# A change to a kernel

A Trainium2 kernel in raw Bass. Each change is traced through the code before it is run; then its result is given, and at the end why.

## The inputs

From the reference program:

~~~python
D_MODEL = 1024
BATCH = 1
SEQ = 512
DEPTH = 2
MLSTM_HEADS = 4
MLSTM_DH = 64
MLSTM_CHUNK = 64
CONV_K = 4
HGRN_HEADS = 4
HGRN_DK = 64
HGRN_DV = 64
HGRN_CHUNK = 32
SWA_Q_HEADS = 8
SWA_KV_HEADS = 2
SWA_DH = 64
WINDOW = 128
ROPE_THETA = 500000.0
ROT_DIM = SWA_DH // 4
D_FF = 4 * D_MODEL
PLE_DIM = 256
EPS = 1e-6
MLSTM_W = MLSTM_HEADS * MLSTM_DH
HGRN_KW = HGRN_HEADS * HGRN_DK
HGRN_VW = HGRN_HEADS * HGRN_DV
SWA_QW = SWA_Q_HEADS * SWA_DH
SWA_KVW = SWA_KV_HEADS * SWA_DH
MIX_W = MLSTM_W + HGRN_VW + SWA_QW
IN_SPLITS = (MLSTM_W, MLSTM_W, MLSTM_W, MLSTM_W, MLSTM_HEADS, MLSTM_HEADS,
             HGRN_KW, HGRN_KW, HGRN_VW, HGRN_VW, SWA_QW, SWA_KVW, SWA_KVW)
IN_W = 4 * MLSTM_W + 2 * MLSTM_HEADS + 2 * HGRN_KW + 2 * HGRN_VW + SWA_QW + 2 * SWA_KVW
N_MEM = 256
HEAD_DIM = 64
ROT_DIM_2 = HEAD_DIM // 4
NEG_INF = -1e30
N_MIXERS = 3
A_HEADS = D_MODEL // HEAD_DIM
A_WIDTH = A_HEADS * HEAD_DIM
A_PATTERNS = ((128, 1), (512, 4), (2048, 16))
A_BLOCK = 64
def setup_inputs(seed=0):
    out = dict(first_inputs(seed))
    for name, value in second_inputs(seed + 1).items():
        if name != "x":
            out[name + "_2"] = value
    return out
def setup_inputs(seed=0):
    import zlib
    import numpy as np
    out = dict(_drawn_inputs(seed))
    spreads = {}
    factors = {'mlstm_conv_b': 6.901,
     'mlstm_norm_g': 3.26,
     'hgrn_lb_logits': 8.0,
     'hgrn_norm_g': 3.203,
     'swa_q_norm_g': 8.0,
     'swa_k_norm_g': 8.0,
     'swa_sinks': 47.648,
     'ple_norm_g': 7.457,
     'ple_post_norm_g': 2.795,
     'b_lam_q1_2': 64.0,
     'b_lam_k1_2': 64.0,
     'b_lam_q2_2': 200.0,
     'b_lam_k2_2': 8.0,
     'b_sub_g_2': 15.405,
     'mix_pre_g_2': 2.777,
     'mix_post_g_2': 3.032,
     'mem_pre_g_2': 3.566,
     'mem_post_g_2': 3.25,
     'ffn_post_g_2': 3.587}
    for name, (base, spread) in spreads.items():
        noise = np.random.default_rng([zlib.crc32(name.encode()), seed]).standard_normal(out[name].shape)
        drawn = base * np.exp(spread * noise) if base else spread * noise
        out[name] = jnp.asarray(drawn.astype(out[name].dtype))
    for name, factor in factors.items():
        out[name] = (out[name] * factor).astype(out[name].dtype)
    return out
~~~

## The kernel

This version passes the check below. Parts that the changes do not touch are left out, as marked.

~~~python
from contextlib import ExitStack
import numpy as np
import concourse.bass as bass
from concourse import mybir
F32 = mybir.dt.float32
F32R = mybir.dt.float32r
I32 = mybir.dt.int32
U8 = mybir.dt.uint8
ALU = mybir.AluOpType
ACT = mybir.ActivationFunctionType
P = 128
S = 512
ST = S // P
D = 1024
DT = D // P
MEM = 256
FF1 = 4096
FF2 = 2816
PLE = 256
LAYERS = 2
EPS = 1e-6
# ... lines 22 to 27 stand in the diff
def win_columns():
    r = lambda a, n: list(range(a, a + n))
    cols = r(_O["mi"], 4) + [-1] * 28 + r(_O["mf"], 4) + [-1] * 92
    cols += r(_O["mq"], 256) + r(_O["mk"], 256) + r(_O["mv"], 256)
    cols += r(_O["hf"], 256) + r(_O["hq"], 256) + r(_O["hi"], 256)
# ... lines 33 to 37 left out
T_GATE, T_MQ, T_MK, T_MV, T_HF, T_HQ, T_HI, T_SV, T_SK, T_SQ, T_MO, T_HG = 0, 1, 3, 5, 7, 9, 11, 13, 14, 15, 19, 21
WIN_T = 23
_VECS = [("in_g", 8, 2), ("b_in", WIN_T, 2), ("mlp_g", 8, 2), ("ple_g", 8, 2), ("post_g", 8, 2),
         ("conv_w", 16, 2), ("conv_b", 4, 2), ("m_g", 2, 2), ("h_g", 2, 2), ("q_g", 1, 2), ("k_g", 1, 2),
         ("f_b", 1, 2), ("lb_logit", 2, 2), ("sinks", 8, 2),
         ("mix_pre", 8, 2), ("mix_post", 8, 2), ("mem_pre", 8, 2), ("mem_kv", 8, 2), ("mem_post", 8, 2),
# ... lines 44 to 67 left out
_TWO_PI = 2 * np.pi
C1 = 6.28125
C2 = float(np.round((_TWO_PI - C1) * 2 ** 20) / 2 ** 20)
C3 = float(np.float32(_TWO_PI - C1 - C2))
MAGIC = 1.5 * 2.0 ** 23
def constants():
    i = np.arange(P)
    rot = np.zeros((P, P), np.float32)
    for base in (0, 64):
        for d in range(8):
            rot[base + d + 8, base + d] = -1.0
            rot[base + d, base + d + 8] = 1.0
    heads = np.zeros((20, 1280), np.float32)
    heads[np.arange(1280) // 64, np.arange(1280)] = 1.0
    halves = np.zeros((P, 38), np.float32)
    halves[:64, 18] = halves[64:, 19] = 1.0
    unit8 = np.zeros((P, 15), np.float32)
    unit8[:, 7] = 1.0
    q, k = np.arange(P)[:, None], np.arange(2 * P)[None, :]
    band = np.where((k > q) & (k <= q + P), 0.0, -BIG).astype(np.float32)
    delta = np.arange(P)[:, None] - (np.arange(896)[None, :] - 384)
    count = (abs(delta) <= 64) * 1 + ((delta % 4 == 0) & (abs(delta) <= 256)) + ((delta % 16 == 0) & (abs(delta) <= 1024))
    dilated = np.where(count > 0, np.log(np.maximum(count, 1)), -BIG).astype(np.float32)
    level = np.zeros((8, P, P), np.float32)
    for j in range(7):
        w = 2 ** j
        s_, l_ = i[:, None], i[None, :]
# ... lines 95 to 101 stand in the diff
    def __init__(self, eng):
        self.eng, self.n, self.reg, self.per = eng, {}, None, {}
        self.unit = self.next = self.groups = self.squares = 0
        self.per_units = 0
    def count(self, sem, more=1):
        n = self.n[sem.name] = self.n.get(sem.name, 0) + more
        per = self.per.get(sem.name, 0) if self.reg is not None else 0
        return self.reg * per + n if per else n
# ... lines 110 to 138 left out
def build(nc, dram, out):
    ctx = ExitStack()
    with ctx:
        sem = lambda name: ctx.enter_context(nc.semaphore(name))
        top = [(nc.sbuf_base + 63) // 64 * 64]
        def place(name, shape, dt=F32, at=None):
            size = int(np.prod(shape[1:])) * (1 if dt == U8 else 4)
            if at is None:
                at, top[0] = top[0], top[0] + (size + 63) // 64 * 64
            return nc.alloc_sbuf_tensor_at(name, shape, dt, offset=at)
# ... lines 149 to 151 left out
        KB = 1024
        x = place("x", [P, DT, S])
        at_a, at_b = region(32 * KB), region(32 * KB)
        a_op = (place("a_hi", [P, DT, S], F32R, at_a), place("a_lo", [P, DT, S], F32R, at_a + 16 * KB))
        b_op = (place("b_hi", [P, DT, S], F32R, at_b), place("b_lo", [P, DT, S], F32R, at_b + 16 * KB))
        w_hi = place("w_hi", [P, SLOTS, KU * P], F32R)
        at_w = region(SLOTS * KU * P * 4)
        w_raw = place("w_raw", [P, SLOTS, KU * P], F32, at_w)
        w_lo = place("w_lo", [P, SLOTS, KU * P], F32R, at_w)
        at_y = top[0]
        y = place("y", [P, 24, S])
        p_hi, p_lo = place("p_hi", [P, 2, S], F32R, at_y), place("p_lo", [P, 2, S], F32R, at_y + 4 * KB)
        at_o, at_v = region(16 * KB), region(16 * KB)
        o = place("o", [P, DT, S], F32, at_o)
        v = place("v", [P, ST, D], F32, at_v)
        sq = place("sq", [P, 2, S], F32, at_o)
        sq_sum = place("sq_sum", [P, S], F32, at_o + 4 * KB)
        root = place("root", [P, S], F32, at_o + 6 * KB)
# ... lines 170 to 178 stand in the diff
        der = place("der", [P, 64])
        r_x = place("r_x", [P, S])
        r_mem = place("r_mem", [P, MEM])
        cos_t, sin_t = place("cos_t", [P, S]), place("sin_t", [P, S])
        m_col, g_r, neg_b = place("m_col", [P, 16]), place("g_r", [P, 72]), place("neg_b", [P, 4])
# ... lines 184 to 188 left out
        sinks_n = place("sinks_n", [P, 8 * LAYERS])
        root_cols = der[:, 58:62]
        assert top[0] <= nc.sbuf_usable_end, (top[0], nc.sbuf_usable_end)
        def in_a(name, shape, kb, dt=F32):
            return place(name, shape, dt, at_a + int(kb * KB))
        def in_b(name, shape, kb, dt=F32):
            return place(name, shape, dt, at_b + int(kb * KB))
        pos_i = (in_b("pos_i", [P, S], 0, I32), place("pos_i2", [P, S], I32, at_y + 8 * KB))
        ang = (in_b("ang", [P, 3, S], 2), place("ang2", [P, 3, S], F32, at_y + 10 * KB))
# ... lines 198 to 204 left out
        h_d = inner("h_d", [P, 4, ST, P], 20)
# ... lines 206 to 212 left out
        m_row = y[:, T_MO:T_MO + 4, :]
# ... lines 214 to 225 left out
        bank = [ctx.enter_context(nc.psum_tensor(f"bank{i}", [P, S], F32)) for i in range(8)]
        SUM_BANK, X_SUM_BANK = 2, 5
        G_BANK = (0, 1, 3, 4)
        W_BANK, F_S, F_T, F_O, F_R = (0, 1), (2, 3), (4, 5), 6, 7
# ... lines 230 to 234 left out
        w_landed = [sem(f"w_landed{i}") for i in range(SLOTS)]
        w_hi_ready, w_lo_ready, unit_done, bank_free = sem("w_hi_ready"), sem("w_lo_ready"), sem("unit_done"), sem("bank_free")
# ... lines 237 to 239 left out
        sq_ready, sq_added, sum_ready, root_ready, recip_ready = (
            sem("sq_ready"), sem("sq_added"), sem("sum_ready"), sem("root_ready"), sem("recip_ready"))
        y_squared, x_squared, r_spread = sem("y_squared"), sem("x_squared"), sem("r_spread")
# ... lines 243 to 272 left out
        f_out, f_taken, f_rot, f_sin, f_cos, f_roped, f_valued, f_v_ready = (
            sem("f_out"), sem("f_taken"), sem("f_rot"), sem("f_sin"), sem("f_cos"), sem("f_roped"),
            sem("f_valued"), sem("f_v_ready"))
        def col(name, layer=0, k=0):
            base, width = VCOL[name]
            return vec[:, base + layer * width + k:base + layer * width + k + 1]
        def operands(stack, layer):
            return (b_op, a_op) if stack == 1 and layer == 1 else (a_op, b_op)
# ... lines 281 to 284 left out
        def qs(q):
            return slice(q * P, (q + 1) * P)
        def half_of(t, e):
            return t[64 * e:64 * e + 64]
        OUT_ORDER = (0, 1, 4, 6, 5, 7, 2, 3)
        def score_banks(l, s):
            first = (WIN_T + 82) * l
# ... lines 292 to 297 stand in the diff
        def bank_in(first, u):
            if u - first < 4:
                return unit_bank(u)
            return 5 if u - first == 4 else W_BANK[(u - first) % 2]
        def keys(q):
# ... lines 303 to 310 left out
        def _(sp):
# ... lines 312 to 318 left out
            def load_rest():
                sp.dma_start(small[:, :], dram["c_small"]).then_inc(loaded, 16)
# ... lines 321 to 323 left out
            for u, (at, kt) in enumerate(STREAM):
                if u >= SLOTS:
                    sp.wait_ge(unit_done, u - SLOTS + 1)
                if kt:
                    sp.dma_start(w_raw[:, u % SLOTS, 0:kt * P], dram["weights"][at, :, 0:kt * P]).then_inc(w_landed[u % SLOTS], 16)
                else:
                    sp.dma_start(w_raw[:, u % SLOTS, :].rearrange("p (n c) -> p n c", n=4),
                                 dram["weights"][at:at + 4, :, 0:2 * P].rearrange("n p c -> p n c")).then_inc(w_landed[u % SLOTS], 16)
# ... lines 332 to 343 left out
        def _(pe):
            c = Counts(pe)
            mm = pe.matmul
            def unit(op, kt=8, cols=S, ready=None):
                u = c.unit
                pe.wait_ge(w_lo_ready, c.by_unit(u + 1))
                if c.begun(u - 3):
                    pe.wait_ge(bank_free, c.by_unit(u - 3))
                for k in range(kt):
                    if ready is not None:
                        pe.wait_ge(ready, c.count(ready))
# ... lines 355 to 365 left out
            def pair(op, ready, cols=S, at=(None, None), behind=None):
                u = c.unit
                pe.wait_ge(w_lo_ready, u + 2)
                if at[0] is not None and u > 0:
                    pe.wait_ge(bank_free, u)
                elif u - 2 > 0:
                    pe.wait_ge(bank_free, u - 2)
                for k in range(8):
                    pe.wait_ge(ready, c.count(ready))
# ... lines 375 to 383 left out
            def column_sums(b, tile, first, last):
                for tb in range(ST):
                    end = mm(bank[b][:, tb:tb + 1], tile[:, qs(tb)], ones, start=first and tb == 0,
                             stop=last and tb == ST - 1, skip_group_check=True)
# ... lines 388 to 390 left out
            def y_columns():
                pe.wait_ge(sq_added, c.count(sq_added, 7))
                pe.wait_ge(root_ready, c.groups)
                column_sums(SUM_BANK, sq_sum, True, False)
                pe.wait_ge(y_squared, c.count(y_squared))
                column_sums(SUM_BANK, y[:, 18, :], False, True)
                spread_root(SUM_BANK)
            def x_columns(k):
                for j in ((k - 1,) if 0 < k < 7 else (6, 7) if k == 7 else ()):
                    pe.wait_ge(x_squared, c.count(x_squared))
                    column_sums(X_SUM_BANK, y[:, 8 + j, :], j == 0, j == 7)
# ... lines 402 to 408 stand in the diff
                if c.groups > 0:
                    pe.wait_ge(root_ready, c.groups)
                c.groups += 1
                mm(bank[SUM_BANK][:, 0:cols], ones.broadcast_to([P, P]), sq_sum[:, 0:cols],
                   start=True, stop=True).then_inc(sum_ready, 1)
            def memory():
                pe.wait_ge(lam_made, c.count(lam_made))
                mm(bank[7][:, 0:2], ones.broadcast_to([P, P]), lam_e, start=True, stop=True).then_inc(lam_summed, 1)
            def mix1(l):
# ... lines 418 to 420 left out
                def half():
                    u, h = c.unit, turn_of["half"]
                    n = u - first
                    if h == 0:
                        pe.wait_ge(w_lo_ready, u + 1)
                        if n >= 7:
                            pe.wait_ge(bank_free, u - 1)
                        elif n >= 5:
                            pe.wait_ge(bank_free, first + 4)
                        elif u - 3 > 0:
                            pe.wait_ge(bank_free, u - 3)
# ... lines 432 to 440 left out
                def turn_tile(t, b):
                    pe.wait_ge(t_made, made + t + 1)
                    for tb in range(ST):
                        last = pe.transpose(bank[b][:, qs(tb)], y[:, t, qs(tb)], ident)
                    last.then_inc(g_valued, 1)
                def prepare():
                    pe.wait_ge(gates_made, l + 1)
# ... lines 448 to 454 stand in the diff
                    for p in range(2):
                        last = mm(bank[6 + p][:, :], heads_c[0:4, qs(p)], m_row[0:4, 3, :], start=True, stop=True)
                    last.then_inc(g_ends, 1)
                def gates(p):
                    if p:
                        pe.wait_ge(m_w_made, 2 * (8 * l + 4))
                    for e in range(2):
                        h = 2 * p + e
                        last = mm(bank[4 + e][:, :], heads_c[0:4, 64 * h:64 * h + 1].broadcast_to([4, P]), m_row[0:4, 2, :],
                                  start=True, stop=True)
                    last.then_inc(g_gate, 1)
                def scores(i):
# ... lines 467 to 472 left out
                    for e in range(2):
                        mm(bank[2 + e][:, j * P:], half_of(y[:, T_MK + p, qs(j)], e), half_of(y[:, T_MQ + p, j * P:], e),
# ... lines 475 to 550 left out
                def rotate(j):
                    pe.wait_ge(g_applied, 9 * l + 2 + j + 1)
                    if j:
                        pe.wait_ge(g_sin, 5 * l + j)
                    mm(bank[6][:, :], rot, y[:, (T_SQ, T_SQ + 1, T_SQ + 2, T_SQ + 3, T_SK)[j], :],
                       start=True, stop=True).then_inc(g_rot, 1)
                def window_scores(s):
                    n, j, q = 16 * l + s, s // 4, s % 4
                    if s == 0:
                        pe.wait_ge(g_roped, 5 * (l + 1))
                        pe.wait_ge(h_taken, 32 * (l + 1))
                        pe.wait_ge(bank_free, first + WIN_T)
# ... lines 563 to 590 left out
                def out_begun(tiles):
# ... lines 592 to 595 left out
                    for k in tiles:
                        pe.wait_ge(h_ready, c.count(h_ready))
# ... lines 598 to 733 left out
            def proj(l):
                base = c.unit
                pe.wait_ge(p_ready, c.count(p_ready, 2))
                for part in range(2):
                    u = c.unit
                    pe.wait_ge(w_lo_ready, u + 1)
                    for j in range(4):
                        if part == 0:
                            pe.wait_ge(bank_free, u - 3 + j)
# ... lines 743 to 763 left out
            def fused(l):
                a = operands(2, l)[0]
                first, pairs, steps = c.unit, PAIRS * l, 4 * PAIRS * l
                diff = l == 1
                def half(h):
                    u = c.unit
                    if h == 0:
                        pe.wait_ge(w_lo_ready, u + 1)
                        pe.wait_ge(bank_free, first if u == first + 2 else u - 1)
# ... lines 773 to 780 left out
                def score(p, q):
                    n = steps + 4 * p + q
                    if q == 0:
                        pe.wait_ge(f_roped, 2 * (pairs + p + 1))
                        if p == 0:
                            pe.wait_ge(bank_free, first + 3)
                    if n > 0:
                        pe.wait_ge(f_exp, 2 * n)
                    for e in range(2):
                        mm(bank[F_S[e]][:, :], half_of(y[:, p, qs(q)], e), half_of(y[:, 8 + p, :], e),
                           start=True, stop=True).then_inc(f_scored, 1)
                def turn(p, q):
                    n = steps + 4 * p + q
                    for e in range(1 if diff else 2):
# ... lines 795 to 798 left out
                        for i in range(ST):
                            last = pe.transpose(bank[F_T[t % 2]][:, qs(i)], prob[:, (2 * n + e) % 4, qs(i)], ident)
                        last.then_inc(f_turned, 1)
                def outputs(p):
                    pe.wait_ge(f_copied, turns(l, p + 1))
                    pe.wait_ge(f_v_ready, pairs + p + 1)
                    if pairs + p > 0:
                        pe.wait_ge(f_taken, pairs + p)
                    for kt in range(ST):
                        if diff:
                            last = mm(bank[F_O][:, :], v[:, kt, qs(p)], prob_t[:, p % 2, kt, :],
                                      start=(kt == 0), stop=(kt == ST - 1))
                            continue
                        for e in range(2):
# ... lines 813 to 827 stand in the diff
                    if diff and r == PAIRS - 1:
                        pe.wait_ge(n_recip_made, 1)
                    for tb in range(ST):
                        last = pe.transpose(bank[F_R][:, qs(tb)], y[:, 16 + r, qs(tb)], ident)
                    last.then_inc(f_valued, 1)
                def out_begun(tiles):
                    for k in tiles:
                        u = c.unit
                        if k == 0:
                            pe.wait_ge(w_lo_ready, u + 2)
                            pe.wait_ge(bank_free, first + 3 * PAIRS)
                            if diff:
                                pe.wait_ge(n_applied, 6)
                        pe.wait_ge(h_ready, c.count(h_ready))
# ... lines 842 to 848 left out
                def norm_sums(tiles):
                    pe.wait_ge(n_squared, tiles[-1] + 1)
                    for i, p in enumerate(tiles):
                        for tb in range(ST):
                            last = mm(bank[F_R][:, ST * i + tb:ST * i + tb + 1], y[:, 16 + p, qs(tb)], ones, start=True, stop=True)
                    last.then_inc(n_summed, 1)
                def norm_spread(p):
                    pe.wait_ge(n_recip_made, 1 if p < 6 else 2)
                    if p == 0:
                        pe.wait_ge(bank_free, first + 3 * PAIRS)
                    if p - 1 > 0:
# ... lines 860 to 867 stand in the diff
                    sum_squares()
                    half(0)
                else:
                    pair(a, a_ready, at=W_BANK, behind=x_columns)
# ... lines 872 to 879 stand in the diff
                        half(0)
                    score(r - 1, 0)
                    if r >= 2:
                        outputs(r - 2)
                    if more:
# ... lines 885 to 887 left out
                    if more:
                        half(0)
                    score(r - 1, 2)
                    if not more and diff:
                        norm_spread(0)
# ... lines 893 to 899 stand in the diff
                        if diff:
                            norm_spread(2)
                            norm_spread(3)
                        else:
                            out_begun((0, 1))
                    turn(r - 1, 2)
# ... lines 906 to 912 stand in the diff
                    else:
                        out_begun((2, 3))
                    turn(r - 1, 3)
                    if more:
                        half(1)
                    if diff and r == PAIRS - 1:
                        pe.wait_ge(f_sin, 2 * (pairs + PAIRS))
                        norm_sums(range(6))
                if diff:
# ... lines 922 to 924 left out
                    pe.wait_ge(f_v_ready, pairs + PAIRS)
# ... lines 926 to 934 left out
            def kv(l):
                h = operands(2, l)[1]
                unit(h, cols=MEM, ready=h_ready)
                pe.wait_ge(sq_added, c.count(sq_added, 8))
                pe.wait_ge(root_ready, c.groups)
# ... lines 940 to 947 left out
            def cross(l):
                a, h = operands(2, l)
                first, heads = c.unit, C_HEADS * l
                def half(k0):
                    u = c.unit
                    if k0 == 0:
                        pe.wait_ge(w_lo_ready, u + 1)
                        pe.wait_ge(bank_free, first if u == first + 2 else u - 1)
# ... lines 956 to 960 left out
                def values(i):
                    if i == 0:
                        pe.wait_ge(bank_free, first)
# ... lines 964 to 967 left out
                def scores(n):
                    pe.wait_ge(bank_free, first + max(2 * n + 2, 3))
                    if n == 0:
                        pe.wait_ge(root_ready, c.groups)
# ... lines 972 to 998 left out
                def out_begun(tiles):
                    for k in tiles:
                        u = c.unit
                        if k == 0:
                            pe.wait_ge(w_lo_ready, u + 2)
                            pe.wait_ge(bank_free, first + 8)
                        pe.wait_ge(h_ready, c.count(h_ready))
# ... lines 1006 to 1075 left out
        def _(act):
# ... lines 1077 to 1079 left out
            def split_hi():
# ... lines 1081 to 1083 left out
                act.wait_ge(w_landed[u % SLOTS], c.by_unit(16 * (u // SLOTS + 1), 4))
                if c.begun(u - SLOTS + 1):
                    act.wait_ge(unit_done, c.by_unit(u - SLOTS + 1))
                f(w_hi[:, u % SLOTS, 0:widths[u]], w_raw[:, u % SLOTS, 0:widths[u]], ACT.Copy).then_inc(w_hi_ready, 1)
                c.next += 1
            def step(work=None):
                if work is not None:
                    work(c.unit)
                if c.next < c.unit + SLOTS:
                    split_hi()
                c.unit += 1
            def ahead(limit):
                for _ in range(c.next, limit + 1):
                    split_hi()
# ... lines 1098 to 1104 left out
            def root_of_columns(b):
                act.wait_ge(sum_ready, c.count(sum_ready))
                act.wait_ge(recip_ready, c.groups)
                c.groups += 1
                f(root_cols, bank[b][:, 0:ST], ACT.Sqrt, bias=eps, scale=1.0 / D).then_inc(root_ready, 1)
# ... lines 1110 to 1113 left out
            def taken(u):
                act.wait_ge(bank_free, c.by_unit(u + 1))
            def square(src, cols=S):
                n = c.squares
                if n - 1 > 0:
                    act.wait_ge(sq_added, n - 1)
                f(sq[:, n % 2, 0:cols], src, ACT.Square).then_inc(sq_ready, 1)
                c.squares += 1
            def root_of_mean(cols=S):
                act.wait_ge(sum_ready, c.count(sum_ready))
                if c.groups > 0:
                    act.wait_ge(recip_ready, c.groups)
                c.groups += 1
                f(root[:, 0:cols], bank[SUM_BANK][:, 0:cols], ACT.Sqrt, bias=eps, scale=1.0 / D).then_inc(root_ready, 1)
            def round_x(dst, k, gain, squared=True):
                act.wait_ge(x_ready, c.count(x_ready))
                f(dst[0][:, k, :], x[:, k, :], ACT.Copy, scale=gain).then_inc(a_hi_ready, 1)
                if squared:
                    square(x[:, k, :])
            def load(l):
                act.wait_ge(vec_loaded, 16)
                act.wait_ge(lam_made, c.count(lam_made))
                load_sqrt()
                for k in range(DT):
                    act.wait_ge(x_landed[k], 16)
                    f(a_op[0][:, k, :], x[:, k, :], ACT.Copy, scale=col("in_g", 0, k)).then_inc(a_hi_ready, 1)
# ... lines 1140 to 1142 left out
                for k in range(DT):
                    square(x[:, k, :])
                    if k in (1, 3):
                        split_hi()
            def memory_squares(first, n):
                act.wait_ge(mem_first_landed, 16)
                for k in range(first, first + n):
                    square(mem[:, k, :], MEM)
            def memory():
                f(lb[:, 2:4], lb[:, 0:2], ACT.Sigmoid)
                f(one_lb[:, 2:4], lb[:, 0:2], ACT.Sigmoid, scale=-1.0)
                act.drain()
# ... lines 1155 to 1161 stand in the diff
                def finish(n):
                    act.wait_ge(bank_free, first + n + 1)
                    t, bias = y[:, n, :], col("b_in", l, n)
                    if n in (T_HF, T_HF + 1):
                        k = n - T_HF
                        f(h_key[:, k, :], t, ACT.Sigmoid, bias=neg_b[:, 2 * l + k:2 * l + k + 1], scale=-1.0)
# ... lines 1168 to 1174 left out
                def gates():
                    act.wait_ge(gates_split, l + 1)
                    f(m_row[0:4, 2, :], m_row[0:4, 2, :], ACT.Exp)
                    act.drain()
                    f(m_row[0:4, 2, :], m_row[0:4, 2, :], ACT.Ln, bias=ones[0:4, :]).then_inc(gates_log, 1)
# ... lines 1180 to 1182 left out
                def gate_ends():
                    act.wait_ge(gates_made, l + 1)
                    f(m_row[0:4, 3, :], m_row[0:4, 3, :], ACT.Exp).then_inc(g_end, 1)
# ... lines 1186 to 1199 left out
                def exps(i):
# ... lines 1201 to 1204 left out
                    for e in range(2):
                        k = 4 * j + 2 * p + e
                        f(m_w[l][i % 2][:, e, j * P:], bank[4 + e][:, j * P:], ACT.Exp, bias=m_col[:, k:k + 1],
                          scale=-1.0).then_inc(m_w_made, 1)
# ... lines 1209 to 1234 left out
                def roots(n, at, columns):
                    act.wait_ge(g_nsum, 3 * l + n + 1)
                    f(g_r[:, at:at + columns], bank[6][:, 0:columns], ACT.Sqrt, bias=eps, scale=1.0 / 64).then_inc(g_root, 1)
                def window_exps(s):
# ... lines 1239 to 1243 left out
                    for e in range(2):
                        i = (2 * n + e) % 8
                        f(s_prob[l][:, 2 * (s % 2) + e, 0:nk], bank[score_banks(l, s)[e]][:, 0:nk], ACT.Exp, bias=stat_n[:, i:i + 1],
                          scale=-1.0, accum_out=stat_d[:, i:i + 1]).then_inc(a_exp, 1)
# ... lines 1248 to 1366 left out
                def sums_kept():
                    act.wait_ge(g_nsum, 3 * (l + 1))
                    f(g_r[:, 56:72], bank[6][:, 0:16], ACT.Copy).then_inc(h_kept, 1)
# ... lines 1370 to 1386 left out
                f(g_r[:, 56:72], g_r[:, 56:72], ACT.Sqrt, bias=eps, scale=1.0 / 64).then_inc(g_root, 1)
# ... lines 1388 to 1396 left out
            def out1(l):
# ... lines 1398 to 1400 left out
                act.wait_ge(ple_landed, c.count(ple_landed, 16))
# ... lines 1402 to 1451 left out
            def out2(l, mixed=False):
                load_sqrt()
                for k in range(8):
                    def squares(u):
# ... lines 1456 to 1460 left out
                        for j in ((2 * k - 6, 2 * k - 5) if mixed and 3 <= k < 7 else ()):
                            act.wait_ge(mem_normed, 8 * l + j + 1)
                            f(b_op[0][:, j, 0:MEM], mem[:, j, :], ACT.Copy, scale=col("mem_kv", l, j)).then_inc(h_hi_ready, 1)
# ... lines 1464 to 1470 left out
            def ahead(limit):
                for _ in range(c.next, limit + 1):
                    split_hi()
            def fused(l):
                first, pairs, steps = c.unit, PAIRS * l, 4 * PAIRS * l
                diff = l == 1
                def exps(p, q):
                    n = steps + 4 * p + q
                    for e in range(2):
# ... lines 1480 to 1484 left out
                        f(prob[:, i % 4, :], bank[F_S[e]][:, :], ACT.Exp, bias=stat_n[:, i % 8:i % 8 + 1],
                          scale=1.0 if diff else -1.0, accum_out=stat_d[:, i % 8:i % 8 + 1]).then_inc(f_exp, 1)
                def copies(p, q):
                    if q == 0 and pairs + p - diff > 0:
                        act.wait_ge(f_out, pairs + p - diff)
                    for e in range(1 if diff else 2):
                        t = turns(l, p) + (q if diff else 2 * q + e)
                        act.wait_ge(f_turned, t + 1)
                        f(prob_t[:, p % 2 if diff else e, :, qs(q)],
                          bank[F_T[t % 2]][:, :].rearrange("p (a b) -> p a b", a=ST), ACT.Copy).then_inc(f_copied, 1)
# ... lines 1495 to 1503 left out
                def norm_square(p):
                    act.wait_ge(n_clamped, p + 1)
                    f(y[:, 16 + p, :], y[:, 16 + p, :], ACT.Square, scale=2.0 ** -32).then_inc(n_squared, 1)
                def norm_root(i, at, columns):
                    act.wait_ge(n_summed, i + 1)
                    f(g_r[:, at:at + columns], bank[F_R][:, 0:columns], ACT.Sqrt, bias=eps_big,
                      scale=1.0 / P).then_inc(n_root_made, 1)
                def values(r):
                    act.wait_ge(f_valued, pairs + r + 1)
                    f(v[:, :, qs(r)], bank[F_R][:, :].rearrange("p (a b) -> p a b", a=ST), ACT.Copy).then_inc(f_v_ready, 1)
# ... lines 1514 to 1552 left out
            def kv(l):
                first = c.unit
                def kept(u):
                    act.wait_ge(unit_done, u + 1)
                    if u == first:
# ... lines 1558 to 1569 stand in the diff
                def values(i):
                    act.wait_ge(c_valued, 4 * l + i + 1)
                    f(v[:, 0:2, 256 * i:256 * i + 256], bank[4 + i][:, :].rearrange("p (a b) -> p a b", a=2),
                      ACT.Copy).then_inc(c_v_ready, 1)
                def exps(n):
# ... lines 1575 to 1614 left out
            def ffn2(l):
                h = operands(2, l)[1]
                split_and_root(X_SUM_BANK)
                def chunk(tiles, last=False):
                    for j in range(tiles):
# ... lines 1620 to 1622 left out
                        def hidden(u):
                            act.wait_ge(f_ready, c.count(f_ready))
# ... lines 1625 to 1657 left out
        def _(dve):
# ... lines 1659 to 1661 left out
            def split_lo():
# ... lines 1663 to 1667 left out
                tt(w_lo[:, u % SLOTS, w], w_raw[:, u % SLOTS, w], f32(w_hi[:, u % SLOTS, w]), ALU.subtract).then_inc(w_lo_ready, 1)
                c.next += 1
            def step(work):
                u = c.unit
                dve.wait_ge(unit_done, c.by_unit(u + 1))
                work(u, bank[unit_bank(u)])
                if c.next < u + SLOTS:
                    split_lo()
                c.unit += 1
            def ahead(limit):
                for _ in range(c.next, limit + 1):
                    split_lo()
# ... lines 1680 to 1686 left out
            def recip_of_columns(dst=None, b=None):
                dve.wait_ge(root_ready, c.count(root_ready))
                dve.reciprocal(root_cols, root_cols).then_inc(recip_ready, 1)
                dve.wait_ge(r_spread, c.count(r_spread))
                if dst is not None:
                    dve.tensor_copy(dst[:, :], bank[b][:, :])
                    dve.drain()
            def recip(dst, cols=S):
                dve.wait_ge(root_ready, c.count(root_ready))
                dve.reciprocal(dst[:, 0:cols], root[:, 0:cols]).then_inc(recip_ready, 1)
                dve.drain()
            def lo_x(dst, k, gain):
                dve.wait_ge(a_hi_ready, c.count(a_hi_ready))
                stt(dst[1][:, k, :], x[:, k, :], gain, f32(dst[0][:, k, :]), ALU.mult, ALU.subtract).then_inc(a_ready, 1)
            def lo_h(h, k, src):
                dve.wait_ge(h_hi_ready, c.count(h_hi_ready))
# ... lines 1703 to 1733 left out
            def tables(stack):
                dve.wait_ge(pos_first_landed if stack == 1 else pos_landed, 16)
# ... lines 1736 to 1751 left out
            def mix1(l):
                first, made = c.unit, WIN_T * l
                def evict(n):
                    u = c.unit
                    dve.wait_ge(unit_done, u + 1)
                    tt(y[:, n, :], bank[bank_in(first, u)][:, :], r_x[:, :], ALU.mult).then_inc(bank_free, 1)
# ... lines 1758 to 1834 left out
                def level_take(lev):
                    if lev == 0:
                        dve.wait_ge(h_zeroed, l + 1)
                    for h in range(4):
                        dve.wait_ge(h_scored, 40 * l + 4 * lev + h + 1)
                        m = level[:, min(lev, 7), :].unsqueeze(1).broadcast_to([P, ST, P])
                        dve.copy_predicated(h_d[l][:, h, :, :], m,
                                            bank[2 + h][:, :].rearrange("p (a b) -> p a b", a=ST)).then_inc(h_taken, 1)
# ... lines 1843 to 1851 left out
                def apply_memory(j):
                    dve.wait_ge(g_spread, 9 * l + j + 1)
                    t = o[:, j, :]
                    stt(t, bank[7 - j][:, :], col("m_g", l, j), t, ALU.mult, ALU.mult).then_inc(g_applied, 1)
                def apply_window(j):
                    dve.wait_ge(g_spread, 9 * l + 2 + j + 1)
                    t = y[:, (T_SQ, T_SQ + 1, T_SQ + 2, T_SQ + 3, T_SK)[j], :]
                    stt(t, bank[7][:, :], col("q_g", l) if j < 4 else col("k_g", l), t, ALU.mult, ALU.mult).then_inc(g_applied, 1)
                def apply_levels(j):
# ... lines 1861 to 1863 left out
                    stt(t, bank[score_banks(l, 15)[j]][:, :], col("h_g", l, j), t, ALU.mult, ALU.mult).then_inc(g_applied, 1)
                def rope_sin(j):
# ... lines 1866 to 1868 left out
                    tt(r_t1[:, j % 2, :], bank[6][:, :], sin_t[:, :], ALU.mult).then_inc(g_sin, 1)
# ... lines 1870 to 1874 left out
                def window_maxima(s):
                    n, j, q = 16 * l + s, s // 4, s % 4
                    nk = P * len(tiles_back(q))
                    for e in range(2):
# ... lines 1879 to 1884 left out
                        dve.tensor_tensor_reduce(out=b[:, 0:nk], in0=b[:, 0:nk], in1=band[:, 0:256] if q else band[:, P:256],
                                                 scale=-1.0, scalar=sink, op0=ALU.add, op1=ALU.min,
# ... lines 1887 to 2006 left out
            def add_to_x(k, final):
                def work(u, b):
                    tt(x[:, k, :], x[:, k, :], b[:, :], ALU.add).then_inc(bank_free, 1)
# ... lines 2010 to 2013 left out
            def out1(l):
# ... lines 2015 to 2017 left out
                for k in range(2):
                    dve.wait_ge(p_hi_ready, c.count(p_hi_ready))
# ... lines 2020 to 2022 left out
            def proj(l):
                base = c.unit
                ahead(base + 3)
                for part in range(2):
                    for j in range(4):
                        if j < 3:
                            dve.wait_ge(e_made, c.count(e_made))
# ... lines 2030 to 2033 left out
                    dve.drain().then_inc(bank_free, 1)
# ... lines 2035 to 2037 left out
            def ffn1(l):
                a, h = operands(1, l)
                def chunk(first=False, last=False):
                    for j in range(8):
                        def hidden(u, b):
                            stt(y[:, 16 + j % 2, :], b[:, :], 0.0, r_x[:, :], ALU.max, ALU.mult).then_inc(bank_free, 1)
# ... lines 2044 to 2059 left out
            def gate(l):
# ... lines 2061 to 2069 left out
                for k in range(8):
                    def gated(u, b):
                        tt(y[:, k, :], b[:, :], r_x[:, :], ALU.mult).then_inc(bank_free, 1)
# ... lines 2073 to 2081 left out
            def post(name, l, gain):
                recip_of_columns()
                for k in range(8):
                    stt(y[:, k, :], y[:, k, :], col(name, l, k), bank[SUM_BANK][:, :], ALU.mult, ALU.mult).then_inc(y_scaled, 1)
# ... lines 2086 to 2092 left out
            def out2(l, mixed=False):
                for k in range(8):
                    step(lambda u, b: dve.tensor_copy(y[:, k, :], b[:, :]).then_inc(bank_free, 1))
# ... lines 2096 to 2099 left out
                    for j in ((2 * k - 6, 2 * k - 5) if mixed and 3 <= k < 7 else ()):
                        dve.wait_ge(h_hi_ready, c.count(h_hi_ready))
                        stt(b_op[1][:, j, 0:MEM], mem[:, j, :], col("mem_kv", l, j), f32(b_op[0][:, j, 0:MEM]),
                            ALU.mult, ALU.subtract).then_inc(h_ready, 1)
            def ahead(limit):
                for _ in range(c.next, limit + 1):
                    split_lo()
            def fused(l):
                first, pairs, steps = c.unit, PAIRS * l, 4 * PAIRS * l
                diff = l == 1
                def evict(r, k):
# ... lines 2111 to 2113 left out
                    if k == 0:
                        stt(t, b[:, :], 0.125, r_x[:, :], ALU.mult, ALU.mult).then_inc(bank_free, 1)
                    else:
                        tt(t, b[:, :], r_x[:, :], ALU.mult).then_inc(bank_free, 1)
                    c.unit += 1
                def maxima(p, q):
                    n = steps + 4 * p + q
                    for e in range(2):
# ... lines 2122 to 2124 left out
                        if diff:
                            dve.tensor_reduce(s, b, axis=mybir.AxisListType.X, op=ALU.max, negate=True).then_inc(f_max, 1)
                        else:
                            dve.tensor_tensor_reduce(out=b, in0=b, in1=dil[:, 384 - P * q:896 - P * q], scale=-1.0, scalar=3e38,
                                                     op0=ALU.add, op1=ALU.min, accum_out=s).then_inc(f_max, 1)
                def normalise(p, q):
# ... lines 2131 to 2134 left out
                    dve.reciprocal(d, d)
# ... lines 2136 to 2140 left out
                        stt(p0, p0, d[:, 0:1], p1, ALU.mult, ALU.subtract).then_inc(f_norm, 1)
                    else:
                        ts(p0, p0, d[:, 0:1], None, ALU.mult).then_inc(f_norm, 1)
                        ts(p1, p1, d[:, 1:2], None, ALU.mult).then_inc(f_norm, 1)
                def take(p):
# ... lines 2146 to 2152 stand in the diff
                    dve.wait_ge(f_sin, 2 * (pairs + r) + k + 1)
                    t = y[:, 8 * k + r, :]
                    tt(t, t, f_t[:, k, :], ALU.add).then_inc(f_roped, 1)
                cut = 1.8446743e19
                def norm_clamped(p):
                    ts(y[:, 16 + p, :], o[:, p, :], cut, -cut, ALU.min, ALU.max).then_inc(n_clamped, 1)
                def norm_recip(i, at, columns):
                    dve.wait_ge(n_root_made, i + 1)
                    r, kept = g_r[:, at:at + columns], g_r[:, 32:32 + columns]
                    scale = 2.0 ** -32 * (1.0 - float(0.8 - 0.6 * np.exp(-0.3)))
                    dve.reciprocal(r, r)
                    ts(kept, bank[F_R][:, 0:columns], 2.0 ** 64, scale, ALU.is_lt, ALU.mult)
                    dve.drain()
                    tt(r, r, kept, ALU.mult)
                    dve.drain().then_inc(n_recip_made, 1)
                def norm_applied(p):
                    dve.wait_ge(n_spread, p + 1)
                    b = W_BANK[p % 2] if p < 6 else (F_R, F_T[0])[p - 6]
                    stt(o[:, p, :], bank[b][:, :], col("sub_g"), o[:, p, :], ALU.mult, ALU.mult).then_inc(n_applied, 1)
                def out_low(tiles):
                    for k in tiles:
                        lo_h(a_op, k, o[:, k, :])
# ... lines 2175 to 2188 left out
                for r in range(1, PAIRS + 1):
# ... lines 2190 to 2192 left out
                    if l == 0 and r == 1:
                        dve.wait_ge(dil_landed, c.count(dil_landed, 16))
# ... lines 2195 to 2246 left out
                ahead(first + 3 * PAIRS + 3)
            def kv(l):
                first = c.unit
                def post_scaled(k):
# ... lines 2251 to 2265 stand in the diff
                first, heads = c.unit, C_HEADS * l
                h = operands(2, l)[1]
                def evict(k):
                    u = c.unit
                    dve.wait_ge(unit_done, u + 1)
                    stt(y[:, k, :], bank[pair_bank(first, u)][:, :], 0.0625, r_x[:, :], ALU.mult, ALU.mult).then_inc(bank_free, 1)
                    c.unit += 1
                def maxima(n):
                    for p in range(2):
                        i = 4 * (n % 2) + 2 * p
                        dve.wait_ge(c_scored, 2 * (heads + n) + p + 1)
                        dve.tensor_reduce(stat_n[:, i:i + 2], bank[2 + p][:, :].rearrange("p (a b) -> p a b", a=2),
                                          axis=mybir.AxisListType.X, op=ALU.max, negate=True).then_inc(c_max, 1)
                def normalise(n):
                    for p in range(2):
# ... lines 2281 to 2283 left out
                        dve.reciprocal(d, d)
# ... lines 2285 to 2322 left out
            def ffn2(l):
                h = operands(2, l)[1]
                split_and_recip(r_x, X_SUM_BANK)
                dve.wait_ge(y_zero, c.count(y_zero))
                def chunk(tiles):
                    for j in range(tiles):
                        def gate_(u, b):
                            tt(y[:, 16, :], b[:, :], r_x[:, :], ALU.mult).then_inc(bank_free, 1)
                        def up(u, b):
                            tt(y[:, 17, :], b[:, :], r_x[:, :], ALU.mult).then_inc(bank_free, 1)
                            dve.drain()
                            dve.wait_ge(act_made, c.count(act_made))
# ... lines 2335 to 2338 left out
                    for k in range(8):
                        step(lambda u, b: tt(y[:, k, :], y[:, k, :], b[:, :], ALU.add).then_inc(bank_free, 1))
# ... lines 2341 to 2360 left out
        def _(pool):
            c = Counts(pool)
            def add_squares(cols=S, tiles=8):
                for k in range(tiles):
                    n = c.squares
                    pool.wait_ge(sq_ready, c.count(sq_ready))
# ... lines 2367 to 2376 left out
            def add_scaled(stride=1):
                for k in range(0, DT, stride):
                    pool.wait_ge(y_scaled, c.count(y_scaled, stride) - stride + 1)
# ... lines 2380 to 2404 left out
            def fused(l):
                for r in range(PAIRS):
                    for k in range(2):
                        pool.wait_ge(f_rot, 2 * (PAIRS * l + r) + k + 1)
# ... lines 2409 to 2515 left out
~~~

## The check

Each version is built for the chip and then run in the instruction-level simulator with its race detector on. The run must end, and the outputs must be finite and agree with the reference within bounds. A version can fail by a data race, a semaphore race, a deadlock, NaN or inf, wrong values, a read of memory that it has not written, or a refusal by the build. The simulator fills memory that was never written with NaN and refuses most reads of bytes that still belong to an earlier tile. The race detector takes semaphore waits and drains, with what follows from them, as order. Queue order serves between TensorE's matmuls and transposes, except in the row-tile case below; on another engine it does not order a compute instruction's write after an earlier compute instruction's read, whatever the distance. It also counts as data races, when nothing orders them, two engines on one PSUM bank and 32-partition quadrant, reads included; two matmuls from different row tiles of one tiling mode into one bank and quadrant; and two Pool instructions in which different Q7 cores both read or both write the same 16 partitions, the cores being counted from each operand's start partition. A wait on an engine's compute instruction covers its earlier compute instructions. Most reads of SBUF or PSUM bytes last written under another tensor's name are refused, padding included.

## Change 1, to the kernel above

~~~diff
--- before.py
+++ after.py
@@ -22,6 +22,7 @@
 BIG = 1e30
 KU = 8
 SLOTS = 4
+KV_TILES = ((0,), (1,), (), (2,), (3,), (), (4,), (5,), (), (6,), (7,), (), (), (), (), ())
 H4, H8 = 256, 512
 _O = dict(mq=0, mk=256, mv=512, mo=768, mi=1024, mf=1028, hq=1032, hf=1288, hi=1544, hg=1800,
           sq=2056, sk=2568, sv=2696)
@@ -95,7 +96,8 @@
         level[j] = (s_ // (2 * w) == l_ // (2 * w)) & (s_ // w % 2 == 0) & (l_ // w % 2 == 1)
     level[7] = np.eye(P)
     tri = (i[:, None] <= i[None, :]).astype(np.float32)
-    small = np.concatenate([np.eye(P, dtype=np.float32), rot, band, np.zeros((P, 1), np.float32), tri, halves, unit8], axis=1)
+    sign = np.where(i % 64 < 8, -1.0, 1.0).astype(np.float32)[:, None]
+    small = np.concatenate([np.eye(P, dtype=np.float32), rot, band, np.zeros((P, 1), np.float32), tri, halves, unit8, sign], axis=1)
     return dict(c_small=small, c_heads=heads, c_dilated=dilated,
                 c_level=np.ascontiguousarray(level.transpose(1, 0, 2)).reshape(P, 8 * P))
 class Counts:
@@ -170,9 +172,9 @@
         r_post = place("r_post", [P, S], F32, at_o + 8 * KB)
         mem = place("mem", [P, DT, MEM], F32, at_v)
         ple = place("ple", [P, 2, S], F32, at_v)
-        small = place("small", [P, 4 * P + 1 + P + 38 + 15])
+        small = place("small", [P, 4 * P + 1 + P + 38 + 15 + 1])
         ident, rot, band, tri = (small[:, a:b] for a, b in ((0, 128), (128, 256), (256, 513), (513, 641)))
-        halves, unit8 = small[:, 641:679], small[:, 679:694]
+        halves, unit8, swap_sign = small[:, 641:679], small[:, 679:694], small[:, 694:695]
         heads_c = place("heads_c", [4, 256])
         level = place("level", [P, 8, P], U8)
         vec = place("vec", [P, NV])
@@ -292,6 +294,7 @@
             outs = (unit_bank(first + WIN_T), unit_bank(first + WIN_T + 1))
             return outs if s % 2 == 0 else tuple(b for b in range(4) if b not in outs)
         PAIRS, C_HEADS = 8, 4
+        ROPE_SWAP = [i + 8 if i < 8 else i - 8 if i < 16 else i for i in range(32)]
         def turns(l, pairs):
             return 8 * pairs if l == 0 else 8 * PAIRS + 4 * pairs
         V_HI, V_SV = 512, 768
@@ -402,7 +405,7 @@
             def spread_root(b):
                 pe.wait_ge(recip_ready, c.groups)
                 for tb in range(ST):
-                    last = mm(bank[b][:, qs(tb)], root_cols[:, tb:tb + 1].broadcast_to([P, P]), ident, start=True, stop=True)
+                    last = pe.transpose(bank[b][:, qs(tb)], root_cols[:, tb:tb + 1].broadcast_to([P, P]), ident)
                 last.then_inc(r_spread, 1)
             def sum_squares(cols=S):
                 pe.wait_ge(sq_added, c.count(sq_added, 8))
@@ -448,7 +451,7 @@
                     pe.wait_ge(bank_free, first + 5)
                     pe.wait_ge(root_ready, c.groups)
                     for tb in range(ST):
-                        last = mm(bank[2][:, 4 * tb:4 * tb + 4], m_row[0:4, 0, qs(tb)], ident[0:4, 0:4], start=True, stop=True)
+                        last = pe.transpose(bank[2][:, 4 * tb:4 * tb + 4], m_row[0:4, 0, qs(tb)], ident[0:4, 0:4])
                     last.then_inc(g_cols, 1)
                     gates(0)
                     pe.wait_ge(g_end, l + 1)
@@ -813,15 +816,6 @@
                             last = mm(half_of(bank[F_O][:, :], e), v[:, kt, P * p + 64 * e:P * p + 64 * e + 64],
                                       prob_t[:, e, kt, :], start=(kt == 0), stop=(kt == ST - 1))
                     last.then_inc(f_out, 1)
-                def rotate(r, k):
-                    pe.wait_ge(bank_free, first + 3 * r + k + 1)
-                    if k == 0 and pairs + r > 0:
-                        pe.wait_ge(f_sin, 2 * (pairs + r))
-                    if k == 1 and r == 0:
-                        pe.wait_ge(f_sin, 2 * pairs + 1)
-                    if k == 1 and r > 0:
-                        pe.wait_ge(f_v_ready, pairs + r)
-                    mm(bank[F_R][:, :], rot, y[:, 8 * k + r, :], start=True, stop=True).then_inc(f_rot, 1)
                 def values(r):
                     pe.wait_ge(bank_free, first + 3 * r + 3)
                     pe.wait_ge(f_sin, 2 * (pairs + r + 1) + (1 if r + 1 < PAIRS else 0))
@@ -860,8 +854,7 @@
                         pe.wait_ge(n_applied, p - 1)
                     b = W_BANK[p % 2] if p < 6 else (F_R, F_T[0])[p - 6]
                     for tb in range(ST):
-                        last = mm(bank[b][:, qs(tb)], g_r[:, ST * p + tb:ST * p + tb + 1].broadcast_to([P, P]), ident,
-                                  start=True, stop=True)
+                        last = pe.transpose(bank[b][:, qs(tb)], g_r[:, ST * p + tb:ST * p + tb + 1].broadcast_to([P, P]), ident)
                     last.then_inc(n_spread, 1)
                 if l == 0:
                     pair(a, a_ready, at=W_BANK)
@@ -872,8 +865,6 @@
                     half(0)
                     spread_root(X_SUM_BANK)
                 half(1)
-                rotate(0, 0)
-                rotate(0, 1)
                 for r in range(1, PAIRS + 1):
                     more = r < PAIRS
                     if more:
@@ -893,7 +884,6 @@
                         norm_spread(1)
                     turn(r - 1, 1)
                     if more:
-                        rotate(r, 0)
                         half(1)
                     score(r - 1, 3)
                     if not more:
@@ -906,7 +896,6 @@
                     values(r - 1)
                     if more:
                         half(0)
-                        rotate(r, 1)
                     elif diff:
                         norm_spread(4)
                         norm_spread(5)
@@ -1155,7 +1144,7 @@
                 f(lb[:, 0:2], lb[:, 0:2], ACT.Copy, scale=0.0).then_inc(lam_exp, 1)
             def tables(stack):
                 act.wait_ge(angles_made, c.count(angles_made))
-                f(sin_t[:, :], ang[stack - 1][:, 0, :], ACT.Sin)
+                f(sin_t[:, :], ang[stack - 1][:, 0, :], ACT.Sin, scale=1.0 if stack == 1 else swap_sign)
                 f(cos_t[:, :], ang[stack - 1][:, 2, :], ACT.Sin, bias=half_pi, scale=-1.0)
             def mix1(l):
                 first = c.unit
@@ -1558,12 +1547,10 @@
                         act.wait_ge(bank_free, first)
                     f(kv_y[:, u - first, :], bank[unit_bank(u)][:, 0:MEM], ACT.Copy).then_inc(bank_free, 1)
                 root_of_columns(SUM_BANK)
-                for k in range(8):
+                for n in range(16):
                     step(kept)
-                    round_x(a_op, k, col("mem_pre", l, k), squared=False)
-                for k in range(8):
-                    step(kept)
-                    square(x[:, k, :])
+                    for k in KV_TILES[n]:
+                        round_x(a_op, k, col("mem_pre", l, k))
             def cross(l):
                 first, heads = c.unit, C_HEADS * l
                 h = operands(2, l)[1]
@@ -2146,7 +2133,11 @@
                     dve.wait_ge(f_out, pairs + p + 1)
                     dve.tensor_copy(o[:, p, :], bank[F_O][:, :]).then_inc(f_taken, 1)
                 def rope_sin(r, k):
-                    dve.wait_ge(f_rot, 2 * (pairs + r) + k + 1)
+                    if k == 1 and r > 0:
+                        dve.wait_ge(f_v_ready, pairs + r)
+                    dve.drain()
+                    dve.stream_shuffle(bank[F_R][:, :], y[:, 8 * k + r, :], ROPE_SWAP).then_inc(f_rot, 1)
+                    dve.drain()
                     tt(f_t[:, k, :], bank[F_R][:, :], sin_t[:, :], ALU.mult).then_inc(f_sin, 1)
                 def rope_add(r, k):
                     dve.wait_ge(f_cos, 2 * (pairs + r) + k + 1)
@@ -2251,15 +2242,18 @@
                     stt(y[:, k, :], y[:, k, :], col("mix_post", l, k), bank[SUM_BANK][:, :], ALU.mult, ALU.mult)
                     dve.drain()
                     tt(x[:, k, :], x[:, k, :], y[:, k, :], ALU.add).then_inc(x_ready, 1)
-                recip_of_columns()
-                for k in range(8):
-                    post_scaled(k)
-                    ahead(first + SLOTS + k)
-                    if k >= 2:
-                        lo_x(a_op, k - 2, col("mem_pre", l, k - 2))
-                for k in (6, 7):
-                    lo_x(a_op, k, col("mem_pre", l, k))
-                ahead(first + 16 + SLOTS - 1)
+                dve.wait_ge(root_ready, c.count(root_ready))
+                dve.reciprocal(root_cols, root_cols).then_inc(recip_ready, 1)
+                ahead(first + SLOTS)
+                dve.wait_ge(r_spread, c.count(r_spread))
+                post_scaled(0)
+                for n in range(16):
+                    for k in KV_TILES[n]:
+                        if k + 1 < 8:
+                            post_scaled(k + 1)
+                    ahead(first + SLOTS + n)
+                    for k in KV_TILES[n]:
+                        lo_x(a_op, k, col("mem_pre", l, k))
                 dve.wait_ge(bank_free, first + 16)
                 c.unit += 16
             def cross(l):
~~~

### Trace

1. The hunks, in the diff's order.
 - `KV_TILES`: 16 tuples naming tiles 0..7 once each.
 - `constants`: a `sign` column is appended to `c_small`.
 - `small` is one column wider; `swap_sign` = column 694.
 - `ROPE_SWAP`: a 32-entry permutation.
 - `spread_root`: four matmuls against `ident` become `pe.transpose`.
 - `prepare`: `m_row` columns go to bank 2 by transpose.
 - `rotate(r, k)` and its four call sites leave the PE queue.
 - `norm_spread`: transpose instead of matmul.
 - ACT `tables`: `sin_t` of stack 2 takes `scale=swap_sign`.
 - ACT `kv`: rounding and squaring merged, spread over 16 steps by `KV_TILES`.
 - DVE `rope_sin`: `stream_shuffle` into `bank[F_R]` (bank 7) raises `f_rot`.
 - DVE `kv`: `recip_of_columns()` is opened up, an `ahead(first + SLOTS)` is put inside it, and the loop is redone.

2. Widths. 128+128+256+1+128+38+15+1 = 695, and `place` gives 4·128+1+128+38+15+1 = 695. 694·4 = 2776 and 695·4 = 2780 bytes both round to 2816, so nothing moves. `swap_sign` is [P, 1], legal as an ACTIVATE pointer scale by the Trainium skill's page on ScalarE. Is it loaded before ACT reads it? Its bytes come with the same DMA as `ident`. Stack 2's tables must follow stack 1's `sin_t` use, and stack 1's transposes already need `ident`. The exact `loaded` waits are left out. No failure is shown.

3. Rotation values. The old matmul gave −y[d+8] at d<8, y[d−8] at 8..15, and 0 elsewhere in each 64. The shuffle gives y[d+8], y[d−8], y[i] for 16..31, and a swapped copy in partitions 32..63. `sin_t` is negated for i%64<8, which restores the sign. Do partitions 16..63 add rubbish? They were unrotated, so cos must be 1 and the angle 0 there; sin is then 0 and the product is 0. The lines building the angles are left out, but the old unrotated lanes require this. Stack 1 keeps `scale=1.0` and its `rot` matmul.

4. The shuffle's hazards. It reads fp32 SBUF and writes fp32 PSUM; the Trainium skill's PSUM page lets VectorE write 4-byte dtypes there. The first `dve.drain()` orders `evict`'s write of y and the earlier `tt` read of bank 7. The second orders the shuffle before `tt(f_t..., bank[F_R]...)`. Pool waits on `f_rot`, now raised when the shuffle has read y, so its later work on that tile follows.
 Bank 7 against PE and ACT, at pairs=0:
 - r=1, k=0: no `values` has run yet.
 - `values(0)` waits `f_sin` ≥ 2·1+1 = 3, thus after the `tt` of (1,0).
 - (1,1) waits `f_v_ready` ≥ 1, so ACT has copied `values(0)` out.
 - r=4: (4,0) follows (3,1), which waited `f_v_ready` ≥ 3; (4,1) waits 4.
 - r=7: (7,1) waits 7; `values(7)` waits `f_sin` ≥ 16.
 Reuse is ordered. The old DVE wait on `f_rot` sat behind `values(r-1)` on PE as well, so the new wait adds no later dependency.

5. Waits lost with `rotate`. Its `bank_free` wait guarded y, now written and read on DVE. Its `f_sin` waits guarded bank 7, covered above. `score` still waits `f_roped`, and `half(0)` still waits `bank_free`. Nothing printed leaned on the removed waits.

6. The transposes. `out = in.T @ identity` gives the same product as `lhsT.T @ ident`. All operands are fp32, and bank 2, 5 or 7 receives fp32. For `prepare`, [4,128] with `ident[0:4, 0:4]` gives [128,4]. A step-0 broadcast was already the stationary operand. An fp32 transpose sets bits, and the later `start=True` in `column_sums` clears them. No fault found.

7. ACT `kv`, squares. `round_x(a_op, k, ...)` now squares at once, so tile 0's square comes at n=0 rather than n=8. Can Pool overwrite `sq_sum` while PE still reads it for the y sums? The square follows a wait on `x_ready`, which DVE raises after `r_spread`. PE raises `r_spread` after `column_sums`. That is ordered.

8. DVE `kv`, first lines:
 `dve.reciprocal(...).then_inc(recip_ready, 1)`, then `ahead(first + SLOTS)`, then `dve.wait_ge(r_spread, ...)`, then `post_scaled(0)`.
 Which units does `ahead(first + 4)` split? `range(c.next, limit + 1)` runs to unit first+4 inclusive. `split_lo` subtracts `w_hi[:, u % SLOTS, w]`, so unit first+4 needs ACT's `w_hi_ready` at first+5. Its wait lines are left out, but the data it reads requires that.

9. When does ACT split unit first+4? `step` does `work`, then `if c.next < c.unit + SLOTS: split_hi()`, then `c.unit += 1`.
 - Steps of the preceding stage end at unit first−1 with c.next = first+3.
 - n=0: c.unit = first; `kept(first)`; first+3 < first+4, so unit first+3 is split; c.next = first+4. Had c.next been first+4 on entry, no split would happen here, with the same result.
 - After that step comes `for k in KV_TILES[0]`, k=0: `round_x` executes `act.wait_ge(x_ready, c.count(x_ready))`.
 - n=1: only this step, with first+4 < first+5, splits unit first+4.
 So `w_hi_ready` stands at first+4 while ACT waits for tile 0's `x_ready`.

10. Who raises that `x_ready`? `post_scaled(0)`: `tt(x[:, k, :], x[:, k, :], y[:, k, :], ALU.add).then_inc(x_ready, 1)`, on DVE, behind `ahead(first + SLOTS)`. DVE waits for ACT's split of first+4, and ACT waits for DVE's `post_scaled(0)`. Both queues are in order, so this is a cycle.

11. Is it really new? Before, the order was `post_scaled(0)`, then `ahead(first + SLOTS + 0)`: `x_ready` rises, ACT rounds tile 0, goes to n=1 and splits first+4. The old order had no slack at that point, and the change swaps it. Could ACT have split first+4 already? That needs c.next = first+5 on entry, with a wait on `unit_done` ≥ first+1 taken in the stage before. `step` never runs that far, and every printed line of `kv` before `round_x` adds no `ahead`. Some lines of the preceding `out2` are left out; nothing printed suggests it.

12. The rest of the loop, for completeness. n=0: `post_scaled(1)`, then `ahead(first+4)`. n=1: `post_scaled(2)`, `ahead(first+5)`, which ACT serves at its n=2 after rounding tile 1. n=2: `ahead(first+6)` needs ACT's step 3, and tile 2 was posted at n=1. n=15: `ahead(first+19)` would need an ACT step n=16, which is beyond `kv`, but the old code's `ahead(first + 16 + SLOTS - 1)` reached the same unit. Only the early call closes a cycle.

13. Weighing. The shuffle, transposes and merged squares close on their waits and drains. The `ahead(first + SLOTS)` placed before `post_scaled(0)` puts DVE and ACT in mutual wait on every schedule at the first `kv`. The forecast is a hang there, with the hidden tail of `out2` on ACT the only doubt.

Verdict before the run: it deadlocks (chance of passing: 9 in 100).

### Result

The version deadlocked.

~~~text
DeadlockException: Deadlock detected!
simulate(): machine quiescent with 10 timeline(s) still parked — deadlock:
  Core 0: ACT waits for PL, PL waits for ACT.
  The program has branches, so an instruction said to be still to come may never run.
  Core 0: ACT is stuck at I-17687 (Activation, kernel.py:1119): x_ready (Sem119) is 48 and must be >= 49. PL I-24656 (TensorTensor, kernel.py:2374) would add 1, but comes 32 instructions after I-24609, where PL is stuck; 43 more instructions would add to it.
  Core 0: PL is stuck at I-24609 (EventSemaphore, just before kernel.py:2365): sq_ready (Sem127) is 88 and must be >= 89. ACT I-17689 (Activation, kernel.py:1109) would add 1, but comes 1 instruction after I-17687, where ACT is stuck; 51 more instructions would add to it.
  Core 0: SP is stuck at I-623 (DMACopy, kernel.py:331): unit_done (Sem117) is 246 and must be >= 247. PE I-8928 (Matmult, kernel.py:366) would add 1, but comes 24 instructions after I-8903, where PE is stuck; 211 more instructions would add to it.
  Core 0: PE is stuck at I-8903 (RegisterAlu, just before kernel.py:366): w_lo_ready (Sem116) is 246 and must be >= 247. DVE I-22279 (Tens
~~~

## Trying a fix

Steps 8 to 10 found it: ACT, at `x_ready` 48 of 49, is `round_x` for tile 0; PE's `w_lo_ready` 246 of 247 is unit `first + SLOTS`. Pool's 88 of 89 only follows. DVE's line is cut. The early `ahead` must stop one unit sooner.

~~~diff
--- before.py
+++ after.py
@@ -2245,5 +2245,5 @@
                 dve.wait_ge(root_ready, c.count(root_ready))
                 dve.reciprocal(root_cols, root_cols).then_inc(recip_ready, 1)
-                ahead(first + SLOTS)
+                ahead(first + SLOTS - 1)
                 dve.wait_ge(r_spread, c.count(r_spread))
                 post_scaled(0)
~~~

ACT splits unit first+3 by its step n=0, before any `x_ready` wait, so the early `ahead` can finish and `post_scaled(0)` follows. Unit first+4 is then split at n=0 of the DVE loop, and each later `ahead` needs only tiles already posted. The old order also waited for `r_spread` before first+4. The risk is what the hang hid: merged squares, layer 1 of the shuffle, and final values. Chance of passing: 85 in 100.

The patched version passed the check.

The run confirms that ending the early `ahead` at unit first+3 ends the hang, and the other hunks passed beside it, none tested alone; the patched version was not run on a chip. The patch cures the fault and adds no wait. It gives up only the split of unit first+4 ahead of the `r_spread` wait. Moving `ahead(first + SLOTS)` behind `post_scaled(0)` would break the same cycle.

## Why change 1 failed

The rule comes from the code: an in-order queue may wait for another engine's work only if that work does not stand behind a signal which the waiting queue raises later. Before the change, `post_scaled(0)` stood ahead of `ahead(first + SLOTS + k)` at k=0, so the signal went out first. The debugging page of the Trainium skill lists unsatisfiable waits as a hang, so a chip would hang too.

The trace in hindsight. The trace's forecast was right. Steps 8 to 10 decided it and hold. The message settles step 11's doubt about ACT's lead, and with it step 13's about the tail of `out2`: PE had no low part for unit first+4, which an extra split by ACT would have let DVE make.

Step 6 is false in "bank 2, 5 or 7 receives fp32": `norm_spread` writes banks 0, 1, 7 and 4, and the other two write banks 2 and 5.

Step 3 (angles), step 2 (`loaded` waits) and step 8 (`split_lo`'s wait) rested on left-out lines. The patched version keeps the shuffle, the transposes and the merged squares, and it passed.

To carry over. When a wait, such as the one inside a prefetch-style call like `ahead`, is moved before an instruction that feeds another engine, find which step produces what it waits for, and check that this step does not stand behind that instruction's signal. For a call like `ahead`, count which unit it reaches.
